# A change to a kernel

A Trainium2 kernel in raw Bass. Each change is traced through the code before it is run; then its result is given, and at the end why.

## The inputs

From the reference program:

~~~python
D_MODEL = 1024
BATCH = 1
SEQ = 256
DEPTH = 1
HEAD_DIM = 64
N_HEADS = D_MODEL // HEAD_DIM
MOBA_HEADS = N_HEADS // 2
DIL_HEADS = N_HEADS - MOBA_HEADS
MOBA_WIDTH = MOBA_HEADS * HEAD_DIM
DIL_WIDTH = DIL_HEADS * HEAD_DIM
MIX_WIDTH = MOBA_WIDTH + DIL_WIDTH
IN_WIDTH = 3 * MIX_WIDTH
MOBA_BLOCK = 256
MOBA_TOPK = 3
MOBA_Q_CHUNK = 32
DIL_PAIRS = ((128, 1), (512, 4), (2048, 16))
DIL_BLOCK = 128
REL_BUCKETS = 32
REL_MAX_EXACT = 16
REL_MAX_DIST = 2048
PEER_HEADS = 8
PEER_N_KEYS = 128
PEER_N_EXPERTS = PEER_N_KEYS * PEER_N_KEYS
PEER_TOPK = 16
PEER_DK = 128
PEER_CHUNK = 128
DEEPNORM_ALPHA = (2 * DEPTH) ** 0.25
DEEPNORM_BETA = (8 * DEPTH) ** -0.25
LN_EPS = 1e-5
NEG_INF = -1e30
kernel_name = "hybrid_moba_dilated_peer_block"
_drawn_inputs = setup_inputs
def setup_inputs(seed: int = 0) -> dict:
    key = jax.random.key(seed)
    ks = jax.random.split(key, 17)
    f32 = jnp.float32
    def nrm(k, shape, s):
        return jax.random.normal(k, shape, f32) * s
    beta = DEEPNORM_BETA
    col_scale = jnp.concatenate([
        jnp.ones((2 * MOBA_WIDTH,), f32), jnp.full((MOBA_WIDTH,), beta, f32),
        jnp.ones((2 * DIL_WIDTH,), f32), jnp.full((DIL_WIDTH,), beta, f32)])
    return {
        "x": nrm(ks[0], (BATCH, SEQ, D_MODEL), 1.0),
        "c": nrm(ks[1], (BATCH, D_MODEL), 1.0),
        "w_ada": nrm(ks[2], (DEPTH, D_MODEL, 6 * D_MODEL), 0.2 * D_MODEL ** -0.5),
        "b_ada": nrm(ks[3], (DEPTH, 6 * D_MODEL), 0.01),
        "w_in": nrm(ks[4], (DEPTH, D_MODEL, IN_WIDTH), D_MODEL ** -0.5) * col_scale,
        "rel_bias": nrm(ks[5], (N_HEADS, REL_BUCKETS), 0.2),
        "gn_moba": 1.0 + nrm(ks[6], (DEPTH, MOBA_WIDTH), 0.02),
        "gn_dil": 1.0 + nrm(ks[7], (DEPTH, DIL_WIDTH), 0.02),
        "w_out": nrm(ks[8], (DEPTH, MIX_WIDTH, D_MODEL), beta * MIX_WIDTH ** -0.5),
        "ln1_g": 1.0 + nrm(ks[9], (DEPTH, D_MODEL), 0.02),
        "ln1_b": nrm(ks[10], (DEPTH, D_MODEL), 0.02),
        "w_q_peer": nrm(ks[11], (DEPTH, D_MODEL, PEER_HEADS * PEER_DK), D_MODEL ** -0.5),
        "sub_keys": nrm(ks[12], (DEPTH, 2, PEER_N_KEYS, PEER_DK // 2), (PEER_DK // 2) ** -0.5),
        "peer_u": nrm(ks[13], (DEPTH, PEER_N_EXPERTS, D_MODEL), beta * D_MODEL ** -0.5),
        "peer_v": nrm(ks[14], (DEPTH, PEER_N_EXPERTS, D_MODEL), beta),
        "ln2_g": 1.0 + nrm(ks[15], (DEPTH, D_MODEL), 0.02),
        "ln2_b": nrm(ks[16], (DEPTH, D_MODEL), 0.02),
    }
def setup_inputs(seed=0):
    import zlib
    import numpy as np
    out = dict(_drawn_inputs(seed))
    spreads = {}
    factors = {'gn_moba': 11.416, 'gn_dil': 12.071, 'ln2_g': 8.351, 'ln2_b': 8.225}
    for name, (base, spread) in spreads.items():
        noise = np.random.default_rng([zlib.crc32(name.encode()), seed]).standard_normal(out[name].shape)
        drawn = base * np.exp(spread * noise) if base else spread * noise
        out[name] = __import__('jax').numpy.asarray(drawn.astype(out[name].dtype))
    for name, factor in factors.items():
        out[name] = (out[name] * factor).astype(out[name].dtype)
    return out
~~~

## The kernel

This version passes the check below. Parts that the changes do not touch are left out, as marked.

~~~python
import math
from contextlib import ExitStack
import numpy as np
import concourse.bass as bass
from concourse import mybir
F32 = mybir.dt.float32
I32 = mybir.dt.int32
U32 = mybir.dt.uint32
ALU = mybir.AluOpType
ACT = mybir.ActivationFunctionType
AX = mybir.AxisListType
P = 128
D = 1024
T = 256
NT = T // P
KC = D // P
HD = 64
NH = 16
CH = 512
BUCKETS = 32
ROW = 384
# ... lines 22 to 25 left out
PH = 8
NK = 128
TOPK = 16
SLOTS = PH * TOPK
PAIR = 2 * TOPK
TURNS = SLOTS // PAIR
RING = 8
# ... lines 33 to 41 stand in the diff
LOADED_LAST = ("q", 0)
SLOT_PLACES = [2, 3, 6, 7, 4, 5, 0, 1]
G1, SH2, SC2, G2 = range(4)
UNITS = [(0, 0, 0, 0), (0, 0, 1, 0), (1, 0, 0, 0), (0, 1, 0, 0), (0, 1, 1, 0), (1, 0, 0, 1), (1, 0, 1, 0), (1, 0, 1, 1),
         (1, 1, 0, 0), (1, 1, 0, 1), (1, 1, 1, 0), (1, 1, 1, 1)]
PLAN = (
    [("wsum", 0), ("bias",), ("wsum", 1), ("wsum", 2), ("wsum", 3), ("modc",), ("qk", 0, 0), ("qk", 0, 1), ("qk", 1, 0), ("qk", 1, 1)]
    + [("wsum", 4)] + [("tflip", j) for j in range(4)]
    + [("modrow", 0), ("S", 0), ("S", 1), ("v", 0, 0), ("wsum", 5), ("Tr", 0), ("Tr", 1), ("modrow", 1), ("v", 0, 1),
       ("PV", 0), ("PV", 1), ("S", 2), ("wsum", 6), ("qk", 2, 0), ("Tr", 2), ("modrow", 2), ("qk", 2, 1), ("PV", 2),
       ("wsum", 7), ("qk", 3, 0), ("modrow", 3), ("wsum", 8), ("qk", 3, 1), ("modrow", 4), ("wsum", 9)]
    + [("tflip", j) for j in range(4, 8)]
    + [("modrow", 5), ("S", 3), ("S", 4), ("v", 1, 0), ("wsum", 10), ("Tr", 3), ("Tr", 4), ("S", 5), ("PV", 3), ("PV", 4),
       ("ny", 0), ("modrow", 6), ("Tr", 5), ("S", 6), ("scale_y", 0), ("S", 7), ("PV", 5), ("yT", 0, 0), ("yT", 0, 1),
       ("Tr", 6), ("wsum", 11), ("wo", 0, 0), ("PV", 6), ("Tr", 7), ("S", 8), ("wo", 0, 1), ("modrow", 7), ("PV", 7), ("ln1a", 0),
# ... lines 57 to 78 stand in the diff
PLACE |= {s: (STEP_BANKS + n % 2, n // 2) for n, s in enumerate(LATE)}
def unit_heads(u):
    t, g, par, half = UNITS[u]
    b0, n = (0, 4) if t == 0 else (2 * half, 2)
    return b0, n, 8 * g + 4 * par + b0
class Steps:
    def __init__(self, eng, sem):
        self.eng, self.sem, self.n = eng, sem, 0
    def then(self, ins):
        ins.then_inc(self.sem, 1)
# ... lines 89 to 97 stand in the diff
        def sb(name, shape, dt=F32):
            return ctx.enter_context(nc.sbuf_tensor(name, shape, dt))
        def sem(name):
            return ctx.enter_context(nc.semaphore(name))
        ring = sb("ring", [P, RING, 2 * D])
        wring = ring[:].rearrange("p r c -> p (r c)").rearrange("p (w k n) -> p w k n", w=WRING, k=KC)
# ... lines 104 to 107 left out
        hT = hT_yT[:].rearrange("p (k t) -> p k t", k=KC)
        x = sb("x", [P, NT, D])
        QT_h2T = sb("QT_h2T", [P, KC * T])
        QT = QT_h2T[:].rearrange("p (b t) -> p b t", b=KC)
# ... lines 112 to 115 left out
        V_x1 = sb("V_x1", [P, NT, D])
        H_s = sb("H_s", [P, NH * T])
        hankel = H_s[:].rearrange("p (h k) -> p h k", h=NH)
        yT = [part.rearrange("p (k c) -> p k c", k=KC) for part in (H_s[:, D:2 * D], hT_yT[:, 0:D])]
        scores = H_s[:].rearrange("p (t h z n) -> p t h z n", t=NT, h=PH, z=2)
        T_h2 = sb("T_h2", [P, NH * T])
        toep = T_h2[:].rearrange("p (h k) -> p h k", h=NH)
        h2 = T_h2[:, 0:NT * D].rearrange("p (t c) -> p t c", t=NT)
        mod = sb("mod", [P, 4, D])
        lnw = sb("lnw", [P, 4, D])
# ... lines 126 to 136 left out
        ident, flip, iota = consts[:, 0:P], consts[:, P:2 * P], consts[:, 2 * P:2 * P + TOPK]
        ones = sb("ones", [P, P])
        zeros = sb("zeros", [P, P])
# ... lines 140 to 145 left out
        skT = sb("skT", [P, NK])
# ... lines 147 to 149 left out
        psum_p = sb("psum_p", [P, len(UNITS), 4])
        prec = sb("prec", [P, len(UNITS), 4])
        ystat = sb("ystat", [P, NT, 3, 2])
# ... lines 153 to 159 stand in the diff
        best = sb("best", [P, TOPK])
        pos = sb("pos", [P, TOPK], U32)
        pij = sb("pij", [P, 2, TOPK], U32)
        eq = acc[:, 3, :].rearrange("p (z k n) -> p z k n", z=2, k=TOPK)
        eij = sb("eij", [P, 2, TOPK])
        esum = sb("esum", [P, TOPK])
        bdiff = sb("bdiff", [P, TOPK])
        bexp = sb("bexp", [P, TOPK])
        bsum = sb("bsum", [P, 2])
        e_all = sb("e_all", [P, NT * SLOTS], I32)
# ... lines 170 to 176 stand in the diff
        w_in = [[sem(f"w_in{i}_{z}") for z in range(2)] for i in range(WRING)]
        c_in, badac_in, bias_in, xT_in, consts_in, x_in, rows_in, ln_in, gnsk_in = (sem(n) for n in (
            "c_in", "badac_in", "bias_in", "xT_in", "consts_in", "x_in", "rows_in", "ln_in", "gnsk_in"))
        wq_in = {"high": sem("wq_high_in"), "low": sem("wq_low_in")}
        biasrow_out, hankel_in = sem("biasrow_out"), sem("hankel_in")
        tanh_ready, cact_ready, hT_ready = sem("tanh_ready"), sem("cact_ready"), sem("hT_ready")
        acc_ready = sem("acc_ready")
        negmax_ready, exp_ready = sem("negmax_ready"), sem("exp_ready")
        sq_ready, y_normed = sem("sq_ready"), sem("y_normed")
        mean_ready, std_ready = sem("mean_ready"), sem("std_ready")
# ... lines 187 to 199 stand in the diff
            b, n = PLACE[step]
            eng.wait_ge(bank_full[b], n + 1)
            return bank[b]
        def freed(step):
            return bank_free[PLACE[step][0]]
        def settle_bank(eng, step):
            b, n = PLACE[step]
            eng.wait_ge(bank_free[b], n + 1)
        def arrived(eng, n, z):
            eng.wait_ge(w_in[n % WRING][z], 16 * (n // WRING + 1))
# ... lines 210 to 214 left out
        def query_weights(eng, t, i):
            if t == 0 and i < 2:
                return lambda k, w=chunk(eng, ("q", 0)): w[:, k, :]
            part = "low" if i < 2 else "high"
            eng.wait_ge(wq_in[part], 32)
            w = [half.rearrange("p (k n) -> p k n", n=CH) for half in halves[part]]
            return lambda k: w[k // (KC // 2)][:, k % (KC // 2), :]
        def chunk_used(eng, key):
            m, c = key
            if m == "ada":
                eng.wait_ge(acc_ready, c + 1)
            elif m == "in":
# ... lines 227 to 236 stand in the diff
            sp.dma_start(cin[:], A["c"]).then_inc(c_in, 16)
            def load(n):
                if n >= WRING:
                    chunk_used(sp, STREAM[n - WRING])
                src = A["w"][n].rearrange("p (k n) -> p k n", k=KC)
# ... lines 242 to 245 left out
            sp.dma_start(badac[:], A["b_ada_c"]).then_inc(badac_in, 16)
            for name, dst in (("relT", relT[:]), ("onehot", onehot), ("maskrow", maskrow)):
                sp.dma_start(dst, A[name]).then_inc(bias_in, 16)
            load(1)
            sp.dma_start(consts[:], A["consts"]).then_inc(consts_in, 16)
            load(2)
            load(3)
            sp.dma_start(xT, A["xT"].rearrange("p (k t) -> p k t", k=KC)).then_inc(xT_in, 16)
# ... lines 254 to 256 left out
            sp.dma_start(A["scratch"], biasrow).then_inc(biasrow_out, 16)
# ... lines 258 to 260 left out
            for n in range(WRING + 2, len(STREAM) - 1):
                if STREAM[n] != LOADED_LAST:
                    load(n)
                if n == 9:
                    sp.dma_start(mod[:].rearrange("p r c -> p (r c)"), A["b_ada_r"].broadcast_to([P, 4 * D])).then_inc(rows_in, 16)
# ... lines 266 to 269 left out
                if n == 13:
                    sp.dma_start(lnw[:].rearrange("p r c -> p (r c)"), A["ln"].broadcast_to([P, 4 * D])).then_inc(ln_in, 16)
            load(CHUNK[LOADED_LAST])
            def load_half(part, z):
                n = CHUNK[("q", 1 if part == "high" else 0)]
                sp.dma_start(halves[part][z], A["w"][n, :, 2 * D * z:2 * D * z + 2 * D]).then_inc(wq_in[part], 16)
# ... lines 276 to 284 left out
            for t in range(NT):
                for n in range(2):
                    half = slice(CH * n, CH * n + CH)
                    sp.wait_ge(out_ready, 2 * t + n + 1)
                    sp.dma_start(out[0, P * t:P * t + P, half], V_x1[:, t, half]).then_inc(out_done, 16)
            sp.wait_ge(out_done, 16 * 2 * NT)
        @block.tensor
        def _(pe):
            def open_bank(step):
                b, n = PLACE[step]
                if n:
                    pe.wait_ge(bank_free[b], n)
                return bank[b], bank_full[b]
            def product(dst, lhs, rhs, n=KC):
# ... lines 299 to 318 stand in the diff
                if kind == "bias":
                    pe.wait_ge(bias_in, 48)
                    nc.tensor.matmul(dst[0:NH, 0:ROW], relT[:], onehot, start=True, stop=True).then_inc(full, 1)
                elif kind == "modc":
                    pe.wait_ge(set_ready, 1)
                    for c in range(4):
                        pe.wait_ge(acc_ready, c + 1)
                        for j in range(4):
                            last = nc.tensor.matmul(dst[:, 4 * c + j:4 * c + j + 1], acc[:, c, P * j:P * j + P],
                                                    ones[:, 0:1], start=True, stop=True)
                    last.then_inc(full, 1)
                elif kind == "qk":
# ... lines 331 to 334 left out
                    for j in range(2):
                        for k in range(KC):
# ... lines 337 to 340 left out
                            last = nc.tensor.matmul(dst[:, T * j:T * j + T], w[:, k, P * (2 * i + j):P * (2 * i + j) + P],
                                                    hT[:, k, :], start=(k == 0), stop=(k == KC - 1))
                    last.then_inc(full, 1)
# ... lines 344 to 355 left out
                elif kind == "S":
# ... lines 357 to 363 left out
                    for j in range(n):
                        last = nc.tensor.matmul(dst[:, keys * j:keys * j + keys], QT[r, 4 * g + b0 + j, P * t:P * t + P],
                                                KT[r, 4 * g + b0 + j, 0:keys], start=True, stop=True)
                    last.then_inc(full, 1)
                elif kind == "Tr":
                    pe.wait_ge(exp_ready, step[1] + 1)
                    pe.wait_ge(consts_in, 16)
                    for j in range(4):
                        last = nc.tensor.transpose(dst[:, P * j:P * j + P], prob[:, step[1] % 2, P * j:P * j + P], ident)
                    last.then_inc(full, 1)
                elif kind == "PV":
# ... lines 375 to 379 left out
                    for j in range(n):
                        c = D // 2 * g + P * (b0 + j) + HD * par
                        for kt in range(t + 1):
                            at = P * ((t + 1) * j + kt)
                            last = nc.tensor.matmul(dst[:, HD * j:HD * j + HD], probT[:, step[1] % 2, at:at + P],
                                                    V_x1[:, kt, c:c + HD], start=(kt == 0), stop=(kt == t))
                    last.then_inc(full, 1)
                elif kind == "yT":
                    t, g = step[1:]
                    pe.wait_ge(y_normed, 2 * t + 2)
                    for j in range(4):
                        last = nc.tensor.transpose(dst[:, P * j:P * j + P], y[:, t, P * (4 * g + j):P * (4 * g + j) + P], ident)
                    last.then_inc(full, 1)
                elif kind == "wo":
# ... lines 394 to 397 left out
                    product(dst[:], lambda k: yT[t][:, k, :], lambda k: w[:, k, :]).then_inc(full, 1)
                elif kind == "hT":
                    t, i = step[1:]
                    pe.wait_ge(h2_ready, t + 1)
                    for j in range(4):
                        last = nc.tensor.transpose(dst[:, P * j:P * j + P], h2[:, t, P * (4 * i + j):P * (4 * i + j) + P], ident)
                    last.then_inc(full, 1)
                elif kind == "q":
# ... lines 406 to 409 left out
                    for j in range(2):
                        c = P * (2 * (i % 2) + j)
                        last = product(dst[:, P * j:P * j + P], lambda k: w(k)[:, c:c + P], lambda k: h2T[:, t, k, :])
                    last.then_inc(full, 1)
                elif kind == "s":
                    t, i, z = step[1:]
                    pe.wait_ge(gnsk_in, 32)
                    settle_bank(pe, ("q", t, i))
                    r = slice(HD * z, HD * z + HD)
# ... lines 419 to 441 stand in the diff
            act.wait_ge(set_ready, 1)
            act.wait_ge(c_in, 16)
            nc.scalar.activation(ctanh[:], cin[:], ACT.Tanh, scale=0.5).then_inc(tanh_ready, 1)
# ... lines 445 to 455 stand in the diff
            def evacuate(step, dst, src):
                nc.scalar.copy(dst, src).then_inc(freed(step), 1)
            def deviation(i, z):
                load_sqrt()
                act.wait_ge(mean_ready, i + 1)
                own.settle()
                own.then(nc.scalar.activation(junk[:], z, ACT.Square, bias=lnst[:, i, 2:3], accum_out=lnst[:, i, 3:4]))
                own.settle()
                nc.scalar.activation(lnst[:, i, 4:5], lnst[:, i, 3:4], ACT.Sqrt, bias=epsc[:], scale=1.0 / D).then_inc(std_ready, 1)
            for step in PLAN:
# ... lines 466 to 476 left out
                elif kind == "S":
# ... lines 478 to 481 left out
                    for j in range(n):
                        part = prob[:, step[1] % 2, keys * j:keys * j + keys]
                        last = nc.scalar.activation(part, part, ACT.Exp, bias=negmax[:, step[1], j:j + 1],
                                                    accum_out=psum_p[:, step[1], j:j + 1])
                    last.then_inc(exp_ready, 1)
# ... lines 487 to 491 left out
                elif kind == "ny":
# ... lines 493 to 501 left out
                    nc.scalar.activation(ystat[:, t, 1, :], ystat[:, t, 0, :], ACT.Sqrt, bias=epsc[:],
                                         scale=1.0 / CH).then_inc(sq_ready, 1)
# ... lines 504 to 506 left out
                elif kind == "hT":
                    t, i = step[1:]
                    evacuate(step, h2T[:, t, 4 * i:4 * i + 4, :], filled(act, step)[:].rearrange("p (j c) -> p j c", j=4))
                elif kind == "q":
                    t, i = step[1:]
                    evacuate(step, qT[:, t, 2 * i:2 * i + 2, :], filled(act, step)[:, 0:2 * P].rearrange("p (j c) -> p j c", j=2))
# ... lines 513 to 544 stand in the diff
            nc.vector.memset(ones[:], 1.0)
            nc.vector.memset(zeros[:], 0.0)
            nc.vector.memset(epsc[:], EPS).then_inc(set_ready, 1)
            dve.wait_ge(tanh_ready, 1)
            own.then(nc.vector.tensor_scalar(ctanh[:], ctanh[:], 1.0, 0.5, ALU.add, ALU.mult))
            own.settle()
            nc.vector.tensor_tensor(cact[:], ctanh[:], cin[:], ALU.mult).then_inc(cact_ready, 1)
            def add_residual(i, gate, f, res, z):
                halves = [slice(CH * n, CH * n + CH) for n in range(2)]
                own.settle()
                for n in range(2):
                    src, ready, taken = f[n]
                    dve.wait_ge(*ready)
                    nc.vector.tensor_tensor(acc[:, n, :], src, gate[:, halves[n]], ALU.mult).then_inc(taken[0], 1)
                for n in range(2):
                    dve.wait_ge(*f[n][2])
                    own.then(nc.vector.scalar_tensor_tensor(z[:, halves[n]], res[:, halves[n]], ALPHA,
                                                            acc[:, n, :], ALU.mult, ALU.add, accum_out=lnst[:, i, n:n + 1]))
                own.settle()
                nc.vector.tensor_scalar(lnst[:, i, 2:3], lnst[:, i, 0:1], lnst[:, i, 1:2], -1.0 / D,
                                        ALU.add, ALU.mult).then_inc(mean_ready, 1)
            def centre(i, z, gain, dst):
                dve.wait_ge(mean_ready, i + 1)
                own.then(nc.vector.scalar_tensor_tensor(dst, z, lnst[:, i, 2:3], gain, ALU.add, ALU.mult))
            def inverse(i):
                dve.wait_ge(std_ready, i + 1)
                nc.vector.reciprocal(lnst[:, i, 5:6], lnst[:, i, 4:5]).then_inc(inverse_ready, 1)
            def scale(i, centred, offset, dst):
# ... lines 573 to 645 stand in the diff
                    dve.wait_ge(bias_in, 48)
                    src = filled(dve, step)
                    nc.vector.tensor_tensor(biasrow, src[0:NH, 0:ROW], maskrow, ALU.add).then_inc(freed(step), 1)
                elif kind == "modc":
                    dve.wait_ge(badac_in, 16)
                    src = filled(dve, step)
                    nc.vector.tensor_tensor(modc[:], src[:, 0:2 * KC], badac[:], ALU.add).then_inc(freed(step), 1)
# ... lines 653 to 656 left out
                    for k in range(KC):
                        nc.vector.tensor_scalar(hT[:, k, :], xT[:, k, :], modc[:, KC + k:KC + k + 1], modc[:, k:k + 1],
                                                ALU.mult, ALU.add).then_inc(hT_ready, 1)
                elif kind == "wsum":
# ... lines 661 to 667 left out
                    part = acc[:, c % 4, :]
                    own.then(nc.vector.tensor_scalar(part, w[:, 0, :], cact[:, 0:1], None, ALU.mult))
                    for k in range(1, KC):
# ... lines 671 to 673 left out
                        ins = nc.vector.scalar_tensor_tensor(part, w[:, k, :], cact[:, k:k + 1], part, ALU.mult, ALU.add)
# ... lines 675 to 677 left out
                elif kind == "madd":
# ... lines 679 to 681 left out
                    part = mod[:, m // 2, CH * (m % 2):CH * (m % 2) + CH]
# ... lines 683 to 713 left out
                elif kind == "scale_y":
# ... lines 715 to 718 left out
                    for g in range(2):
                        half = y[:, t, CH * g:CH * g + CH]
                        nc.vector.tensor_scalar(half, half, ystat[:, t, 2, g:g + 1], None, ALU.mult).then_inc(y_normed, 1)
                elif kind == "yT":
# ... lines 723 to 725 left out
                    nc.vector.tensor_tensor(yT[t][:, 4 * g:4 * g + 4, :], src[:].rearrange("p (j c) -> p j c", j=4),
                                            gn[:, 4 * g:4 * g + 4].unsqueeze(2).broadcast_to([P, 4, P]),
                                            ALU.mult).then_inc(freed(step), 1)
# ... lines 729 to 734 left out
                elif kind == "ln1b":
                    t = step[1]
                    dve.wait_ge(rows2_ready, 1)
                    centre(t, x[:, t, :], mod[:, SC2, :], h2[:, t, :])
                    inverse(t)
                    scale(t, h2[:, t, :], mod[:, SH2, :], h2[:, t, :]).then_inc(h2_ready, 1)
                    dve.wait_ge(h2_ready, t + 1)
                elif kind == "x1":
                    t = step[1]
# ... lines 744 to 798 stand in the diff
            pool.wait_ge(ln_in, 16)
            for m in range(2, 6):
                settle_bank(pool, ("modrow", m))
            filled(pool, ("tflip", 7))
            own.then(nc.gpsimd.tensor_tensor(H_s[:, 0:D], lnw[:, 1, :], mod[:, SC2, :], ALU.mult))
            own.settle()
            own.then(nc.gpsimd.tensor_tensor(mod[:, SH2, :], mod[:, SH2, :], H_s[:, 0:D], ALU.add))
            own.then(nc.gpsimd.tensor_tensor(mod[:, SC2, :], mod[:, SC2, :], lnw[:, 0, :], ALU.mult))
            own.settle()
            pool.sem_inc(rows2_ready, 1)
            pool.wait_ge(inverse_ready, 1)
            filled(pool, ("PV", len(UNITS) - 1))
            own.then(nc.gpsimd.tensor_scalar(V_x1[:, 0, :], x[:, 0, :], lnst[:, 0, 2:3], lnst[:, 0, 5:6], ALU.add, ALU.mult))
            own.settle()
# ... lines 813 to 832 stand in the diff
    large = BUCKETS // 2 + (np.log(n / 16) / math.log(2048 / 16) * 16).astype(np.int32)
    bucket = np.where(dist < 16, np.maximum(dist, 0), np.minimum(large, BUCKETS - 1))
    onehot = ((np.arange(BUCKETS)[:, None] == bucket) & (dist >= 0)).astype(np.float32)
    times = sum(((dist % d == 0) & (dist >= 0) & (dist <= w)).astype(np.int32) for w, d in ((128, 1), (512, 4), (2048, 16)))
# ... lines 837 to 841 left out
def kernel(**inputs):
# ... lines 843 to 867 left out
    feeds, A = {}, {}
    for name, v in arrays.items():
        v = np.ascontiguousarray(v)
        feeds[f"in_{name}"] = v
        A[name] = nc.dram_tensor(f"in_{name}", v.shape, mybir.dt.from_np(v.dtype), kind="ExternalInput").ap()
    A["scratch"] = nc.dram_tensor("scratch", (NH, ROW), F32, kind="Internal").ap()
# ... lines 874 to 877 left out
~~~

## The check

Each version is built for the chip and then run in the instruction-level simulator with its race detector on. The run must end, and the outputs must be finite and agree with the reference within bounds. A version can fail by a data race, a semaphore race, a deadlock, NaN or inf, wrong values, a read of memory that it has not written, or a refusal by the build. The simulator fills memory that was never written with NaN and refuses most reads of bytes that still belong to an earlier tile.

## Change 1, to the kernel above

~~~diff
--- before.py
+++ after.py
@@ -33,9 +33,8 @@
 WRING = 4
 TAKEN = -3e38
 DIAGS = 4
-ROUTE_AT = (2, 8)
-LN2_AT = (2, 4)
-ROUTE_LATE_AT = (6, 10)
+PIECES = 12
+EXP_PIECE = 7
 STREAM = [("ada", 0), ("ada", 1), ("ada", 2), ("ada", 3), ("in", 0), ("in", 1), ("ada", 4), ("in", 2), ("ada", 5),
           ("ada", 6), ("in", 3), ("ada", 7), ("in", 4), ("ada", 8), ("ada", 9), ("in", 5), ("ada", 10), ("ada", 11),
           ("out", 0), ("q", 0), ("out", 1), ("q", 1)]
@@ -57,22 +56,42 @@
        ("v", 1, 1), ("Tr", 8), ("S", 9),
        ("PV", 8), ("ln1b", 0), ("Tr", 9), ("S", 10), ("PV", 9), ("hT", 0, 0), ("hT", 0, 1),
        ("Tr", 10), ("S", 11), ("q", 0, 0), ("PV", 10), ("Tr", 11), ("s", 0, 0, 0), ("s", 0, 0, 1), ("PV", 11), ("ny", 1),
-       ("route", 0), ("q", 0, 1), ("free", 0), ("scale_y", 1), ("q", 0, 2), ("q", 0, 3), ("yT", 1, 0), ("yT", 1, 1),
+       *[("piece", 0, j) for j in range(PIECES)], ("q", 0, 1), ("free", 0), ("scale_y", 1), ("q", 0, 2), ("q", 0, 3), ("yT", 1, 0), ("yT", 1, 1),
        ("s", 0, 1, 0), ("s", 0, 1, 1), ("s", 0, 2, 0), ("s", 0, 2, 1),
-       ("wo", 1, 0), ("free", 1), ("dots", 0), ("wo", 1, 1), ("free", 2), ("dots", 1), ("ln1a", 1), ("s", 0, 3, 0), ("s", 0, 3, 1),
-       ("slots", 0), ("slots", 1), ("ln1b", 1), ("hT", 1, 0), ("hT", 1, 1), ("dots", 2), ("q", 1, 2), ("slots", 2),
-       ("dots", 3), ("slots", 3), ("dots", 4), ("slots", 4), ("q", 1, 3), ("route", 1), ("q", 1, 0), ("dots", 5), ("slots", 5),
-       ("dots", 6), ("slots", 6), ("dots", 7), ("q", 1, 1), ("slots", 7), ("dots", 8)]
-    + [("s", 1, i, z) for i in range(4) for z in range(2)] + [("slots", 8)]
-    + [("route", 2)] + [(kind, p) for p in range(9, 12) for kind in ("dots", "slots")]
-    + [("x1", 1)] + [(kind, p) for p in range(12, 14) for kind in ("dots", "slots")]
-    + [("route", 3)] + [(kind, p) for p in range(14, 16) for kind in ("dots", "slots")]
+       ("wo", 1, 0), ("free", 1), ("dot", 0), ("dot", 1), ("wo", 1, 1), ("free", 2), ("dot", 2), ("dot", 3),
+       ("ln1a", 1), ("s", 0, 3, 0), ("s", 0, 3, 1),
+       ("slot", 0), ("slot", 1), ("slot", 2), ("slot", 3), ("ln1b", 1), ("hT", 1, 0), ("hT", 1, 1)]
+    + [("piece", 1, j) for j in range(4)] + [("dot", 4), ("piece", 1, 4), ("piece", 1, 5), ("dot", 5), ("q", 1, 2), ("slot", 4), ("slot", 5)]
+    + [("piece", 1, 6), ("piece", 1, 7), ("dot", 6), ("piece", 1, 8), ("dot", 7), ("slot", 6), ("slot", 7)]
+    + [("piece", 1, 9), ("piece", 1, 10), ("dot", 8), ("piece", 1, 11), ("dot", 9), ("slot", 8), ("slot", 9), ("q", 1, 3), ("dot", 10),
+       ("dot", 11), ("slot", 10), ("slot", 11), ("q", 1, 0), ("dot", 12), ("dot", 13), ("slot", 12), ("slot", 13),
+       ("dot", 14), ("dot", 15), ("q", 1, 1), ("slot", 14), ("slot", 15), ("dot", 16), ("dot", 17)]
+    + [("s", 1, i, z) for i in range(4) for z in range(2)]
 )
+def gather_steps(i):
+    turn, s = divmod(i, PAIR)
+    out = [("dot", i)] if i >= 18 else []
+    if turn == 0:
+        out += [("piece", 2, i - 16)] if 16 <= i < 16 + PIECES else []
+        out += [("piece", 3, 3 * (i - 28) + j) for j in range(3)] if i >= 28 else []
+        out += [("x1", 1)] if i == 20 else []
+    elif turn < NT * TURNS - 1:
+        out += [("piece", 2 * turn + 2, s - 2)] if 2 <= s < 2 + PIECES else []
+        out += [("piece", 2 * turn + 3, s - 18)] if 18 <= s < 18 + PIECES else []
+    if turn == TURNS:
+        out += [("ln2a", 0)] if s == 3 else []
+        out += [("ln2b", 0)] if s == 7 else []
+        out += [("ln2c", 0, n) for n in range(2)] if s == 10 else []
+    if i >= 16:
+        out += [("slot", i)]
+    return out
+PLAN += [step for i in range(16, NT * SLOTS) for step in gather_steps(i)]
+PLAN += [("ln2a", 1), ("ln2b", 1), ("ln2c", 1, 0), ("ln2c", 1, 1)]
 for _m in range(8):
     PLAN.insert(PLAN.index(("modrow", _m)) + (7 if _m == 0 else 3), ("madd", _m))
 CHUNK = {key: n for n, key in enumerate(STREAM)}
 STEP_BANKS = 6
-NO_FILL = ("ny", "scale_y", "ln1a", "ln1b", "x1", "route", "madd", "wsum", "free", "dots", "slots")
+NO_FILL = ("ny", "scale_y", "ln1a", "ln1b", "x1", "piece", "madd", "wsum", "free", "dot", "slot", "ln2a", "ln2b", "ln2c")
 FILLS = [s for s in PLAN if s[0] not in NO_FILL]
 LATE = [("wo", t, n) for t in range(NT) for n in range(2)]
 PLACE = {s: (n % STEP_BANKS, n // STEP_BANKS) for n, s in enumerate(s for s in FILLS if s not in LATE)}
@@ -89,9 +108,6 @@
         self.n = self.n + 1
     def settle(self):
         self.eng.wait_ge(self.sem, self.n)
-    def settle_here(self, gate):
-        self.settle()
-        self.eng.sem_inc(gate, 1)
 def build(nc, A, out):
     ctx = ExitStack()
     with ctx:
@@ -153,7 +169,7 @@
         lnst = sb("lnst", [P, 2 * NT, 6])
         junk = sb("junk", [P, D], mybir.dt.bfloat16)
         diag = sb("diag", [P, DIAGS, P])
-        swork = sb("swork", [P, 2, 2, NK])
+        swork = sb("swork", [P, 2, NK])
         v16 = sb("v16", [P, 2, TOPK])
         i16 = sb("i16", [P, 2, TOPK], U32)
         cand = acc[:, 2, :].rearrange("p (i n) -> p i n", i=2)
@@ -170,7 +186,7 @@
         g_all = sb("g_all", [P, NT * SLOTS])
         pre = sb("pre", [P, PAIR])
         gel = sb("gel", [P, PAIR])
-        idx = sb("idx", [P, 2, TOPK], I32)
+        weight = sb("weight", [P, PAIR])
         bank = [ctx.enter_context(nc.psum_tensor(f"bank{i}", [P, CH], F32))[:] for i in range(8)]
         bank_full = [sem(f"bank_full{i}") for i in range(len(bank))]
         bank_free = [sem(f"bank_free{i}") for i in range(len(bank))]
@@ -187,13 +203,11 @@
         inverse_ready, x1_ready, h2_ready, rows2_ready = sem("inverse_ready"), sem("x1_ready"), sem("h2_ready"), sem("rows2_ready")
         set_ready = sem("set_ready")
         dve_step, act_step, pool_step = sem("dve_step"), sem("act_step"), sem("pool_step")
-        dve_gate, pool_gate = sem("dve_gate"), sem("pool_gate")
-        best_ready, bexp_ready, e_ready = sem("best_ready"), sem("bexp_ready"), sem("e_ready")
-        idx_staged = sem("idx_staged")
+        best_ready, bexp_ready, e_ready, g_ready = sem("best_ready"), sem("bexp_ready"), sem("e_ready"), sem("g_ready")
         slot_in = [sem(f"slot_in{i}") for i in range(RING)]
-        slot_free = sem("slot_free")
-        dots_ready, gelu_ready, diag_ready = sem("dots_ready"), sem("gelu_ready"), sem("diag_ready")
-        f_ready, f_taken, out_ready, out_done = sem("f_ready"), sem("f_taken"), sem("out_ready"), sem("out_done")
+        ring_free, slot_done = sem("ring_free"), sem("slot_done")
+        dots_ready, diag_ready = sem("dots_ready"), sem("diag_ready")
+        f_taken, out_ready, out_done = sem("f_taken"), sem("out_ready"), sem("out_done")
         def tile_sum(t):
             return (bank[STEP_BANKS:], bank[:2])[t]
         def filled(eng, step):
@@ -227,10 +241,6 @@
                 filled(eng, (("qk", 0, 1), ("qk", 1, 1), ("v", 0, 1), ("qk", 2, 1), ("qk", 3, 1), ("v", 1, 1))[c])
             else:
                 raise ValueError("nothing follows this chunk")
-        def parts(turn, p):
-            if isinstance(turn, int) and turn == NT * TURNS - 1 and p == PAIR // 2 - 1:
-                return slice(2 * p, 2 * p + 1), slice(2 * p + 1, 2 * p + 2)
-            return (slice(2 * p, 2 * p + 2),)
         block = ctx.enter_context(nc.Block())
         @block.sync
         def _(sp):
@@ -299,20 +309,25 @@
                 for k in range(n):
                     last = nc.tensor.matmul(dst, lhs(k), rhs(k), start=(k == 0), stop=(k == n - 1))
                 return last
-            def slot(turn, t, s, opens=False):
-                pe.wait_ge(diag_ready, turn * PAIR + (s + 1))
+            def slot(i):
+                t, s = divmod(i, SLOTS)
+                pe.wait_ge(diag_ready, i + 1)
                 for n in range(2):
-                    last = nc.tensor.matmul(tile_sum(t)[n], diag[:, s % DIAGS, :],
-                                            ring[:, SLOT_PLACES[s % RING], D + CH * n:D + CH * n + CH], start=opens, stop=False)
-                last.then_inc(slot_free, 1)
+                    last = nc.tensor.matmul(tile_sum(t)[n], diag[:, i % DIAGS, :],
+                                            ring[:, SLOT_PLACES[i % RING], D + CH * n:D + CH * n + CH],
+                                            start=(s == 0), stop=(s == SLOTS - 1))
+                last.then_inc(slot_done, 1)
             for step in PLAN:
                 kind = step[0]
-                if kind == "slots":
-                    for s in (2 * step[1], 2 * step[1] + 1):
-                        if s == 0:
-                            for late in LATE[-2:]:
-                                settle_bank(pe, late)
-                        slot(0, 0, s, opens=(s == 0))
+                if kind == "slot":
+                    i = step[1]
+                    if i == 0:
+                        for late in LATE[-2:]:
+                            settle_bank(pe, late)
+                    if i == SLOTS:
+                        for b in range(2):
+                            pe.wait_ge(bank_free[b], sum(1 for place in PLACE.values() if place[0] == b))
+                    slot(i)
                 if kind in NO_FILL:
                     continue
                 dst, full = open_bank(step)
@@ -419,23 +434,6 @@
                     for j in range(2):
                         last = nc.tensor.matmul(dst[:, P * j:P * j + P], qT[r, t, 2 * i + j, :], skT[r, :], start=True, stop=True)
                     last.then_inc(full, 1)
-            def close(t):
-                for n in range(2):
-                    last = nc.tensor.matmul(tile_sum(t)[n][:, 0:1], zeros[:], zeros[:, 0:1], start=False, stop=True)
-                last.then_inc(f_ready, 1)
-            with pe.Fori(1, TURNS) as turn:
-                for s in range(PAIR):
-                    slot(turn, 0, s)
-            close(0)
-            for s in range(PAIR):
-                if s == 0:
-                    for b in range(2):
-                        pe.wait_ge(bank_free[b], sum(1 for place in PLACE.values() if place[0] == b))
-                slot(TURNS, 1, s, opens=(s == 0))
-            with pe.Fori(TURNS + 1, NT * TURNS) as turn:
-                for s in range(PAIR):
-                    slot(turn, 1, s)
-            close(1)
         @block.scalar
         def _(act):
             own = Steps(act, act_step)
@@ -445,11 +443,18 @@
             def route_exp(head):
                 act.wait_ge(best_ready, head + 1)
                 nc.scalar.activation(bexp[:], bdiff[:], ACT.Exp, accum_out=bsum[:, 0:1]).then_inc(bexp_ready, 1)
-            def gelus(turn, p0, p1):
-                for p in range(p0, p1):
-                    for n, part in enumerate(parts(turn, p)):
-                        act.wait_ge(dots_ready, turn * (PAIR // 2) + (p + n + 1))
-                        nc.scalar.activation(gel[:, part], pre[:, part], ACT.Gelu).then_inc(gelu_ready, 1)
+            def weigh(i):
+                r = i % PAIR
+                act.wait_ge(dots_ready, i + 1)
+                own.then(nc.scalar.activation(gel[:, r:r + 1], pre[:, r:r + 1], ACT.Gelu))
+                if i % TOPK == 0:
+                    act.wait_ge(g_ready, i // TOPK + 1)
+                own.settle()
+                own.then(nc.scalar.mul(weight[:, r:r + 1], gel[:, r:r + 1], g_all[:, i:i + 1]))
+                own.settle()
+                if i >= DIAGS:
+                    act.wait_ge(slot_done, i - DIAGS + 1)
+                nc.scalar.mul(diag[:, i % DIAGS, :], ident, weight[:, r:r + 1]).then_inc(diag_ready, 1)
             def load_sqrt():
                 own.settle()
                 own.then(nc.scalar.activation(spare[:], epsc[:], ACT.Sqrt))
@@ -513,32 +518,20 @@
                 elif kind == "s":
                     t, i, z = step[1:]
                     evacuate(step, scores[:, t, 2 * i:2 * i + 2, z, :], filled(act, step)[:, 0:2 * P].rearrange("p (j n) -> p j n", j=2))
-                elif kind == "route":
+                elif kind == "piece" and step[2] == EXP_PIECE:
                     route_exp(step[1])
                 elif kind == "free":
                     if step[1] == 0:
                         act.wait_ge(acc_ready, 12)
                         filled(act, ("q", 0, 1))
-                        act.sem_inc(slot_free, RING // 2)
+                        act.sem_inc(ring_free, RING // 2)
                     else:
                         filled(act, ("wo", 1, step[1] - 1))
-                        act.sem_inc(slot_free, RING // 4)
-                elif kind == "dots":
-                    gelus(0, step[1], step[1] + 1)
-            def turn_body(turn, between):
-                for p in range(PAIR // 2):
-                    if p in between:
-                        between[p]()
-                    gelus(turn, p, p + 1)
-            def routes(turn, p0, p1):
-                return {p0: lambda: route_exp(2 * turn + 2), p1: lambda: route_exp(2 * turn + 3)}
-            with act.Fori(1, TURNS) as turn:
-                turn_body(turn, routes(turn, *ROUTE_AT))
-            turn_body(TURNS, {LN2_AT[0]: lambda: deviation(NT, V_x1[:, 0, :])} | routes(TURNS, *ROUTE_LATE_AT))
-            with act.Fori(TURNS + 1, NT * TURNS - 1) as turn:
-                turn_body(turn, routes(turn, *ROUTE_AT))
-            turn_body(NT * TURNS - 1, {})
-            deviation(NT + 1, V_x1[:, 1, :])
+                        act.sem_inc(ring_free, RING // 4)
+                elif kind == "dot":
+                    weigh(step[1])
+                elif kind == "ln2a":
+                    deviation(NT + step[1], V_x1[:, step[1], :])
         @block.vector
         def _(dve):
             own = Steps(dve, dve_step)
@@ -573,73 +566,65 @@
                 own.settle()
                 dve.wait_ge(inverse_ready, i + 1)
                 return nc.vector.scalar_tensor_tensor(dst, centred, lnst[:, i, 5:6], offset, ALU.mult, ALU.add)
-            def dots(turn, t, p0, p1):
-                for p, (n, part) in ((p, at) for p in range(p0, p1) for at in enumerate(parts(turn, p))):
-                    for s in range(part.start, part.stop):
-                        r = SLOT_PLACES[s % RING]
-                        dve.wait_ge(slot_in[r], turn * (16 * PAIR // RING) + 16 * (s // RING + 1))
-                        last = nc.vector.tensor_tensor_reduce(ring[:, r, 0:D], ring[:, r, 0:D], h2[:, t, :], 1.0, 0.0,
-                                                              ALU.mult, ALU.add, pre[:, s:s + 1])
-                    last.then_inc(dots_ready, 1)
-                    dve.wait_ge(gelu_ready, turn * (PAIR // 2) + (p + n + 1))
-                    for s in range(part.start, part.stop):
-                        dve.wait_ge(slot_free, turn * PAIR + (RING + s - DIAGS + 1))
-                        nc.vector.tensor_scalar(diag[:, s % DIAGS, :], ident, gel[:, s:s + 1],
-                                                g_all[:, bass.ds(turn * PAIR + s, 1)], ALU.mult, ALU.mult).then_inc(diag_ready, 1)
-            def route(turn, both, h):
-                def settle():
-                    own.settle_here(dve_gate)
-                settle()
-                own.then(nc.vector.tensor_copy(swork[:, 0], both))
-                settle()
-                for z in range(2):
-                    own.then(nc.vector.max(v16[:, z, 0:8], swork[:, 0, z, :]))
-                settle()
-                for z in range(2):
-                    own.then(nc.vector.max_index(i16[:, z, 0:8], v16[:, z, 0:8], swork[:, 0, z, :]))
-                    own.then(nc.vector.match_replace(swork[:, 1, z, :], v16[:, z, 0:8], swork[:, 0, z, :], TAKEN))
-                settle()
-                for z in range(2):
-                    own.then(nc.vector.max(v16[:, z, 8:16], swork[:, 1, z, :]))
-                settle()
-                for z in range(2):
-                    own.then(nc.vector.max_index(i16[:, z, 8:16], v16[:, z, 8:16], swork[:, 1, z, :]))
+            def dot(i):
+                r = SLOT_PLACES[i % RING]
+                dve.wait_ge(slot_in[r], 16 * (i // RING + 1))
+                nc.vector.tensor_tensor_reduce(ring[:, r, 0:D], ring[:, r, 0:D], h2[:, i // SLOTS, :], 1.0, 0.0,
+                                               ALU.mult, ALU.add, pre[:, i % PAIR:i % PAIR + 1]).then_inc(dots_ready, 1)
+            def route(head, piece):
+                t, h = divmod(head, PH)
+                both = scores[:, t, h]
+                cube = [P, 2, TOPK, TOPK]
                 square = [P, TOPK, TOPK]
-                own.then(nc.vector.tensor_tensor(cand[:, 0, :].rearrange("p (i j) -> p i j", i=TOPK),
-                                                 v16[:, 0, :].unsqueeze(2).broadcast_to(square),
-                                                 v16[:, 1, :].unsqueeze(1).broadcast_to(square), ALU.add))
-                settle()
-                own.then(nc.vector.max(best[:, 0:8], cand[:, 0, :]))
-                settle()
-                own.then(nc.vector.max_index(pos[:, 0:8], best[:, 0:8], cand[:, 0, :]))
-                own.then(nc.vector.match_replace(cand[:, 1, :], best[:, 0:8], cand[:, 0, :], TAKEN))
-                settle()
-                own.then(nc.vector.max(best[:, 8:16], cand[:, 1, :]))
-                settle()
-                nc.vector.tensor_scalar(bdiff[:], best[:], best[:, 0:1], None, ALU.subtract).then_inc(best_ready, 1)
-                own.then(nc.vector.max_index(pos[:, 8:16], best[:, 8:16], cand[:, 1, :]))
-                settle()
-                own.then(nc.vector.tensor_scalar(pij[:, 0, :], pos[:], 4, None, ALU.logical_shift_right))
-                own.then(nc.vector.tensor_scalar(pij[:, 1, :], pos[:], TOPK - 1, None, ALU.bitwise_and))
-                settle()
-                cube = [P, 2, TOPK, TOPK]
-                own.then(nc.vector.tensor_tensor(eq[:], pij[:].unsqueeze(3).broadcast_to(cube),
-                                                 iota.unsqueeze(1).unsqueeze(1).broadcast_to(cube), ALU.is_equal))
-                settle()
-                own.then(nc.vector.tensor_tensor(eq[:], eq[:], i16[:].unsqueeze(2).broadcast_to(cube), ALU.mult))
-                settle()
-                own.then(nc.vector.tensor_reduce(eij[:], eq[:], AX.X, ALU.add))
-                settle()
-                own.then(nc.vector.scalar_tensor_tensor(esum[:], eij[:, 0, :], float(NK), eij[:, 1, :], ALU.mult, ALU.add))
-                settle()
-                at = turn * PAIR + TOPK * h
-                here = bass.ds(at, TOPK)
-                nc.vector.tensor_copy(e_all[:, here], esum[:]).then_inc(e_ready, 1)
-                dve.wait_ge(bexp_ready, turn * 2 + (h + 1))
-                own.then(nc.vector.reciprocal(bsum[:, 1:2], bsum[:, 0:1]))
-                settle()
-                own.then(nc.vector.tensor_scalar(g_all[:, here], bexp[:], bsum[:, 1:2], None, ALU.mult))
-                settle()
+                here = slice(TOPK * head, TOPK * head + TOPK)
+                own.settle()
+                if piece == 0:
+                    dve.wait_ge(consts_in, 16)
+                    for z in range(2):
+                        settle_bank(dve, ("s", t, h // 2, z))
+                    for z in range(2):
+                        own.then(nc.vector.max(v16[:, z, 0:8], both[:, z, :]))
+                elif piece == 1:
+                    for z in range(2):
+                        own.then(nc.vector.match_replace(swork[:, z, :], v16[:, z, 0:8], both[:, z, :], TAKEN))
+                    own.then(nc.vector.max_index(i16[:, 0, 0:8], v16[:, 0, 0:8], both[:, 0, :]))
+                elif piece == 2:
+                    for z in range(2):
+                        own.then(nc.vector.max(v16[:, z, 8:16], swork[:, z, :]))
+                    own.then(nc.vector.max_index(i16[:, 1, 0:8], v16[:, 1, 0:8], both[:, 1, :]))
+                elif piece == 3:
+                    own.then(nc.vector.tensor_tensor(cand[:, 0, :].rearrange("p (i j) -> p i j", i=TOPK),
+                                                     v16[:, 0, :].unsqueeze(2).broadcast_to(square),
+                                                     v16[:, 1, :].unsqueeze(1).broadcast_to(square), ALU.add))
+                    own.then(nc.vector.max_index(i16[:, 0, 8:16], v16[:, 0, 8:16], swork[:, 0, :]))
+                elif piece == 4:
+                    own.then(nc.vector.max(best[:, 0:8], cand[:, 0, :]))
+                    own.then(nc.vector.max_index(i16[:, 1, 8:16], v16[:, 1, 8:16], swork[:, 1, :]))
+                elif piece == 5:
+                    own.then(nc.vector.match_replace(cand[:, 1, :], best[:, 0:8], cand[:, 0, :], TAKEN))
+                    own.then(nc.vector.max_index(pos[:, 0:8], best[:, 0:8], cand[:, 0, :]))
+                elif piece == 6:
+                    own.then(nc.vector.max(best[:, 8:16], cand[:, 1, :]))
+                elif piece == EXP_PIECE:
+                    nc.vector.tensor_scalar(bdiff[:], best[:], best[:, 0:1], None, ALU.subtract).then_inc(best_ready, 1)
+                    own.then(nc.vector.max_index(pos[:, 8:16], best[:, 8:16], cand[:, 1, :]))
+                    own.settle()
+                    own.then(nc.vector.tensor_scalar(pij[:, 0, :], pos[:], 4, None, ALU.logical_shift_right))
+                    own.then(nc.vector.tensor_scalar(pij[:, 1, :], pos[:], TOPK - 1, None, ALU.bitwise_and))
+                elif piece == 8:
+                    own.then(nc.vector.tensor_tensor(eq[:], pij[:].unsqueeze(3).broadcast_to(cube),
+                                                     iota.unsqueeze(1).unsqueeze(1).broadcast_to(cube), ALU.is_equal))
+                elif piece == 9:
+                    own.then(nc.vector.tensor_tensor(eq[:], eq[:], i16[:].unsqueeze(2).broadcast_to(cube), ALU.mult))
+                elif piece == 10:
+                    own.then(nc.vector.tensor_reduce(eij[:], eq[:], AX.X, ALU.add))
+                else:
+                    nc.vector.scalar_tensor_tensor(e_all[:, here], eij[:, 0, :], float(NK), eij[:, 1, :],
+                                                   ALU.mult, ALU.add).then_inc(e_ready, 1)
+                    dve.wait_ge(bexp_ready, head + 1)
+                    own.then(nc.vector.reciprocal(bsum[:, 1:2], bsum[:, 0:1]))
+                    own.settle()
+                    nc.vector.tensor_scalar(g_all[:, here], bexp[:], bsum[:, 1:2], None, ALU.mult).then_inc(g_ready, 1)
             for step in PLAN:
                 kind = step[0]
                 if kind == "bias":
@@ -744,55 +729,24 @@
                     filled(dve, ("PV", len(UNITS) - 1))
                     centre(t, x[:, t, :], lnw[:, 0, :], V_x1[:, t, :])
                     own.then(scale(t, V_x1[:, t, :], lnw[:, 1, :], V_x1[:, t, :]))
-                elif kind == "route":
-                    head = step[1]
-                    dve.wait_ge(consts_in, 16)
-                    for z in range(2):
-                        settle_bank(dve, ("s", 0, head // 2, z))
-                    before = own.n
-                    route(head // 2, scores[:, 0, head], head % 2)
-                    route_steps = own.n - before
-                elif kind == "dots":
-                    dots(0, 0, step[1], step[1] + 1)
-            for t in range(NT):
-                for i in range(4):
-                    for z in range(2):
-                        settle_bank(dve, ("s", t, i, z))
-            base = own.n - 2 * route_steps
-            flat = H_s[:].rearrange("p (g z n) -> p g z n", z=2, n=NK)
-            def scores_of(head):
-                return flat[:, bass.ds(head, 1)].rearrange("p g z n -> p (g z) n")
-            def turn_body(turn, t, between):
-                for p in range(PAIR // 2):
-                    if p in between:
-                        between[p]()
-                    dots(turn, t, p, p + 1)
-            def routes(turn, p0, p1):
-                return {p0: lambda: route(turn + 1, scores_of(2 * turn + 2), 0),
-                        p1: lambda: route(turn + 1, scores_of(2 * turn + 3), 1)}
-            def ln2a(t):
-                f = [(tile_sum(t)[n], (f_ready, t + 1), (f_taken, 2 * t + n + 1)) for n in range(2)]
-                add_residual(NT + t, mod[:, G2, :], f, V_x1[:, t, :], V_x1[:, t, :])
-            def ln2b(t):
-                centre(NT + t, V_x1[:, t, :], lnw[:, 2, :], h2[:, t, :])
-                inverse(NT + t)
-                for n in range(2):
+                elif kind == "piece":
+                    route(*step[1:])
+                elif kind == "dot":
+                    dot(step[1])
+                elif kind == "ln2a":
+                    t = step[1]
+                    f = [(tile_sum(t)[n], (slot_done, SLOTS * (t + 1)), (f_taken, 2 * t + n + 1)) for n in range(2)]
+                    if t == 0:
+                        dve.wait_ge(x1_ready, 1)
+                    add_residual(NT + t, mod[:, G2, :], f, V_x1[:, t, :], V_x1[:, t, :])
+                elif kind == "ln2b":
+                    t = step[1]
+                    centre(NT + t, V_x1[:, t, :], lnw[:, 2, :], h2[:, t, :])
+                    inverse(NT + t)
+                elif kind == "ln2c":
+                    t, n = step[1:]
                     half = slice(CH * n, CH * n + CH)
                     scale(NT + t, h2[:, t, half], lnw[:, 3, half], V_x1[:, t, half]).then_inc(out_ready, 1)
-            with dve.Fori(1, TURNS) as turn:
-                own.n = turn * (2 * route_steps) + base
-                turn_body(turn, 0, routes(turn, *ROUTE_AT))
-            own.n = base + TURNS * 2 * route_steps
-            dve.wait_ge(x1_ready, 1)
-            turn_body(TURNS, 1, {LN2_AT[0]: lambda: ln2a(0), LN2_AT[1]: lambda: ln2b(0)} | routes(TURNS, *ROUTE_LATE_AT))
-            base = own.n - (TURNS + 1) * 2 * route_steps
-            with dve.Fori(TURNS + 1, NT * TURNS - 1) as turn:
-                own.n = turn * (2 * route_steps) + base
-                turn_body(turn, 1, routes(turn, *ROUTE_AT))
-            own.n = base + (NT * TURNS - 1) * 2 * route_steps
-            turn_body(NT * TURNS - 1, 1, {})
-            ln2a(1)
-            ln2b(1)
         @block.gpsimd
         def _(pool):
             own = Steps(pool, pool_step)
@@ -813,20 +767,16 @@
             own.then(nc.gpsimd.tensor_tensor(V_x1[:, 0, :], V_x1[:, 0, :], lnw[:, 0, :], ALU.mult))
             own.settle()
             nc.gpsimd.tensor_tensor(V_x1[:, 0, :], V_x1[:, 0, :], lnw[:, 1, :], ALU.add).then_inc(x1_ready, 1)
-            with pool.Fori(0, NT * TURNS) as turn:
-                for h in range(2):
-                    pool.wait_ge(e_ready, turn * 2 + (h + 1))
-                    pool.sem_inc(pool_gate, 1)
-                    nc.gpsimd.tensor_copy(idx[:, h, :], e_all[:, bass.ds(turn * PAIR + TOPK * h, TOPK)]).then_inc(idx_staged, 1)
-                    pool.wait_ge(idx_staged, turn * 2 + (h + 1))
-                    pool.sem_inc(pool_gate, 1)
-                    for k in range(TOPK):
-                        s = TOPK * h + k
-                        r = SLOT_PLACES[s % RING]
-                        pool.wait_ge(slot_free, turn * PAIR + (s + 1))
-                        pool.sem_inc(pool_gate, 1)
-                        nc.gpsimd.indirect_dma_start(ring[:, r, :], None, A["experts"],
-                                                     bass.IndirectOffsetOnAxis(ap=idx[:, h, k:k + 1], axis=0)).then_inc(slot_in[r], 16)
+            for i in range(NT * SLOTS):
+                r = SLOT_PLACES[i % RING]
+                if i % TOPK == 0:
+                    pool.wait_ge(e_ready, i // TOPK + 1)
+                if i < RING:
+                    pool.wait_ge(ring_free, i + 1)
+                else:
+                    pool.wait_ge(slot_done, i - RING + 1)
+                nc.gpsimd.indirect_dma_start(ring[:, r, :], None, A["experts"],
+                                             bass.IndirectOffsetOnAxis(ap=e_all[:, i:i + 1], axis=0)).then_inc(slot_in[r], 16)
 def shape_constants():
     dist = (T - 1) - np.arange(ROW)
     n = np.maximum(dist, 1).astype(np.float32)
~~~

### Trace

1. Hunks in order.
- Constants: `ROUTE_AT`, `LN2_AT` and `ROUTE_LATE_AT` go; `PIECES = 12` and `EXP_PIECE = 7` come.
- PLAN: `route`/`dots`/`slots` become `piece`/`dot`/`slot`, `gather_steps` appends slots 16 to 255, and NO_FILL takes the new names.
- `settle_here` and the gate semaphores go.
- `swork` shrinks to `[P, 2, NK]`, `idx` goes and `weight` `[P, 32]` comes.
- Semaphores: `g_ready`, `ring_free` and `slot_done` come; `slot_free`, `gelu_ready`, `idx_staged` and `f_ready` go.
- `parts` goes.
- PE: `slot(i)` with its own start/stop flags; `close` and the loops go.
- ScalarE: `weigh` builds `diag`.
- VectorE: `dot(i)`, twelve-piece `route`, and `ln2a/b/c` as plan steps.
- GpSimd: unrolled gathers indexed straight from `e_all`.

2. Space and names. Per partition `swork` drops 2048 to 1024 bytes, `idx` frees 128 and `weight` takes 128, so use falls. Every new name has a definition; `weight` is written by `nc.scalar.mul(weight[:, r:r+1], ...)` before the diag multiply reads it.

3. Plan coverage. Dots 0..17 are explicit and `i >= 18` adds the rest. Slots 0..15 are explicit and `i >= 16` adds the rest. Heads 0 and 1 are explicit. Turn 0: head 2 at i=16..27, and head 3 as 3*(i-28)+j for i=28..31, giving 0..11. Turn 1: head 4 at s=2..13 and head 5 at s=18..29. Turn 6 gives heads 14 and 15; turn 7 adds none. All sixteen heads appear once, in order, without interleaving.

4. Do the fills keep their banks? FILLS filters out NO_FILL, and the order q(1,2), q(1,3), q(1,0), q(1,1), then s(1,·,·) is as before. PLACE is unchanged, and so are the totals that PE waits for on banks 0 and 1.

5. Ring gate. `free` adds 4, 2, 2 to `ring_free`, in the same places and behind the same waits as the old increments. Gather 0 needs 1, gather 4 needs 5, gather 7 needs 8. Gather 8 needs `slot_done` 1, gather 255 needs 248. Each reuse waits for the slot eight earlier. `slot_done` rises on the second matmul; the TensorE page of the Trainium skill says matmuls complete in program order, so both reads of the row are over. The dot's in-place write is covered too: slot i waits `diag_ready`, which follows `act.wait_ge(dots_ready, i + 1)`. At most one gather is in flight per `slot_in[r]`, so a count of 16*(i//8+1) is unambiguous.

6. Can the plan deadlock? Dot i needs the gather of i, hence slot i-8; `weigh(i)` needs slot i-4. Dot 4 needs slot 0, and slots 0..3 precede it. Dot 7 needs slot 3. Dot 11 needs slot 7, already listed. Dot 15 needs slots up to 11, and 13 precedes it. Dot 17 needs slot 13; slots 14 and 15 precede it. Dot 18 onward stands beside slot i. Slot 0 waits for wo(1,0) and wo(1,1), freed in `ln1a` 1, listed earlier. Gather 16 needs `e_ready` 2: head 1's piece 11 precedes dot 9. Gather 32 needs head 2, done at i=27; gather 48 head 3, done at i=31; gather 240 head 15, done in turn 6. `piece 11` waits `bexp_ready`, raised by ScalarE at piece 7. Every wait points backward in the plan.

7. ScalarE chain. `weigh` settles after Gelu and after the weight multiply; `g_ready` is awaited at each multiple of 16. Does ScalarE read `ident` before its load? Dot 0's `dots_ready` follows piece 0's `dve.wait_ge(consts_in, 16)` on VectorE, so the load is ordered. `diag[:, i % 4]` is reused after `slot_done` i-3, that is, after slot i-4.

8. Wrap at 32 of `pre`, `gel`, `weight`. Dot 32 writes `pre[0]` after gather 32, hence slot 24, hence diag 24, hence Gelu 0. The earlier diag read of `weight[0]` is over because `weigh(31)` awaited slot 27. The old values are dead.

9. Routing hazards. Every piece opens with `own.settle()`. Within a piece, pairs are independent: piece 1 writes `swork` and `i16[:,0,0:8]`; piece 3 writes `cand` and `i16[:,0,8:16]`, reading `v16` and `swork`, written in pieces 0 to 2 and settled by its opening; piece 5 reads `cand[:,0]` twice. Piece 7 settles before `pij` reads `pos`. Piece 9 reads all of `i16`, finished by piece 4. Scores are never overwritten, since the replace writes `swork`, so dropping the copy loses nothing.

10. Operations without the private count. `e_all`, `g_all` and `bdiff` increment other semaphores. May ScalarE's exp of head 3 (i=30) overwrite `bexp` while `g_all` of head 2 still reads it? ScalarE has not awaited `g_ready` 3 yet; that comes at i=32. It waits `best_ready` 4, raised by `bdiff` of head 3, several settled VectorE operations after that `g_all`. The PSUM page calls VectorE's queue strict FIFO, and a semaphore on an operation fires at completion; settled piece waits lie between, so the read is over. `best` and `bdiff` reuse is closed by the `bexp_ready` wait.

11. Values. `e_all` is 128*i+j, at most 16383, below 2^24, so the fp32 result converts exactly to int32. The diagonal is ident times gelu times g, the same product as before. `nc.scalar.mul` takes a `[P, 1]` fp32 multiplier; ScalarE accepts a per-partition scale.

12. PSUM sums. Slot 0 and slot 128 start on banks 6,7 and 0,1; each bank holds one group, ended at s=127. Slot 128 first waits for all frees of banks 0 and 1. `ln2a` waits `slot_done` 128 or 256 before reading; for tile 0 PE is by then writing other banks.

13. Second norm. `ln2a` 0 (i=131) uses `acc` 0 and 1, while head 10's `cand` and `eq` lie in `acc` 2 and 3. `ln2b` (i=135) overwrites `h2[:,0]` after slot 127, so after dot 127. `x1` 1 at i=20 precedes `ln2a` 1; tile 0 waits `x1_ready`. ScalarE's deviation waits `mean_ready`; VectorE waits `std_ready`, then overwrites `V_x1`. Counts 3 and 4 follow 1 and 2 in order.

14. Weighing. No fault is found. The riskiest new access is ScalarE's rewrite of `bexp` for head 3, closed by `act.wait_ge(best_ready, head + 1)` with VectorE's in-order completion. A residual risk is an operand form of `nc.scalar.mul`. The forecast is that the version passes.

Verdict before the run: it passes the check (chance of passing: 88 in 100).

### Result

The version passed the check. It also gave the right result on a Trainium2 chip.

## Why change 1 passed

A near version failed with a semaphore race:

~~~text
SemaphoreRace: PE (I-914) increments semaphore 167:slot_free from 8 to 9 and is not ordered after Pool (I-5669)'s wait for it >= 7, which can be met by Activation (I-2015) (incremented it to 8) and also by this update: on hardware the wait may pass after either.
~~~

From that version to this one (the hunks that bear on the fault; 2 others are left out):

~~~diff
--- before.py
+++ after.py
@@ -206,5 +206,5 @@
         best_ready, bexp_ready, e_ready, g_ready = sem("best_ready"), sem("bexp_ready"), sem("e_ready"), sem("g_ready")
         slot_in = [sem(f"slot_in{i}") for i in range(RING)]
-        slot_free = sem("slot_free")
+        ring_free, slot_done = sem("ring_free"), sem("slot_done")
         dots_ready, diag_ready = sem("dots_ready"), sem("diag_ready")
         f_taken, out_ready, out_done = sem("f_taken"), sem("out_ready"), sem("out_done")
@@ -317,5 +317,5 @@
                                             ring[:, SLOT_PLACES[i % RING], D + CH * n:D + CH * n + CH],
                                             start=(s == 0), stop=(s == SLOTS - 1))
-                last.then_inc(slot_free, 1)
+                last.then_inc(slot_done, 1)
             for step in PLAN:
                 kind = step[0]
@@ -525,8 +525,8 @@
                         act.wait_ge(acc_ready, 12)
                         filled(act, ("q", 0, 1))
-                        act.sem_inc(slot_free, RING // 2)
+                        act.sem_inc(ring_free, RING // 2)
                     else:
                         filled(act, ("wo", 1, step[1] - 1))
-                        act.sem_inc(slot_free, RING // 4)
+                        act.sem_inc(ring_free, RING // 4)
                 elif kind == "dot":
                     weigh(step[1])
@@ -772,5 +772,8 @@
                 if i % TOPK == 0:
                     pool.wait_ge(e_ready, i // TOPK + 1)
-                pool.wait_ge(slot_free, i + 1)
+                if i < RING:
+                    pool.wait_ge(ring_free, i + 1)
+                else:
+                    pool.wait_ge(slot_done, i - RING + 1)
                 nc.gpsimd.indirect_dma_start(ring[:, r, :], None, A["experts"],
                                              bass.IndirectOffsetOnAxis(ap=e_all[:, i:i + 1], axis=0)).then_inc(slot_in[r], 16)
~~~

The easiest place to break was the ring credit that admits a gather. ScalarE's `free` steps raise the credit by 4, 2 and 2; PE raises by one per finished slot. Here `ring_free` takes only ScalarE's increments and gates gathers 0 to 7; `slot_done` takes only PE's and gates gather 8 onward with `i - RING + 1`. So neither wait can be met by the other engine's increment.

The near version put both on `slot_free`. Its message names PE's step from 8 to 9, and Pool's wait for 7 (gather 6 in the code), which Activation's step to 8 or PE's could meet. Slot 0 needs `diag_ready` 1, issued by `weigh(0)` before `free` 2, so nothing printed orders PE's increment after Activation's last one or after Pool's wait. The rule comes from the message.

The passing kernel before the change also mixed both on `slot_free`. There VectorE's `dve.wait_ge(slot_free, ...)` reaches 8 at slot 3, in `dots` 1, before `ln1a` 1. PE's slot 0 waits for the `wo` banks, likely freed in that `ln1a`, whose branch is left out. If so, that ordered all eight credits before PE's first increment. The change moved the diagonal to ScalarE and removed that wait.

The trace in hindsight. Step 5 decided it: it sorts gathers 0 to 7 onto `ring_free` and the rest onto `slot_done`, with recounted thresholds 1, 5, 8, then 1 and 248. Step 5 does not say that each semaphore has a single incrementing engine, which is the point the near version lacked. Step 6's "freed in `ln1a` 1" rests on a left-out branch. Step 10 takes completion order from a strict FIFO queue, so that part is an inference. The result settles the doubt about the operand form of `nc.scalar.mul`, since the build took it and the chip gave the right result; no race was reported on `bexp`.

To carry over. When a change moves work to another engine and drops a wait, list for each semaphore which engines increment it and check that each increment is still ordered after every wait that does not count it, or after the increments that wait counts; otherwise give each incrementing engine its own semaphore.
